# A change to a kernel

A Trainium2 kernel in raw Bass. Each change is traced through the code before it is run; then its result is given, and at the end why.

## The inputs

From the reference program:

~~~python
D_MODEL = 1024
BATCH = 1
SEQ = 512
DEPTH = 1
HEAD_DIM = 64
A_Q_HEADS = 8
A_KV_HEADS = 2
B_Q_HEADS = 8
B_KV_HEADS = 2
A_Q = A_Q_HEADS * HEAD_DIM
A_KV = A_KV_HEADS * HEAD_DIM
B_Q = B_Q_HEADS * HEAD_DIM
B_KV = B_KV_HEADS * HEAD_DIM
IN_COLS = A_Q + 2 * A_KV + B_Q + 2 * B_KV + 2 * D_MODEL
Q_BLOCK = 128
WINDOW = 128
GRID_W = 64
ROPE_THETA = 10000.0
N_EXPERTS = 32
TOP_K = 4
D_FF = 1024
SWIGLU_LIMIT = 7.0
SWIGLU_ALPHA = 1.702
MOE_BLOCK = 128
EPS = 1e-6
NEG_INF = -1e30
kernel_name = "hybrid_gated_gqa_window_sink_moe_encoder"
_drawn_inputs = setup_inputs
def setup_inputs(seed: int = 0) -> dict:
    key = jax.random.key(seed)
    ks = jax.random.split(key, 20)
    f32 = jnp.float32
    nrm = lambda k, shape: jax.random.normal(k, shape, dtype=f32)
    L, D, E, F = DEPTH, D_MODEL, N_EXPERTS, D_FF
    return {
        "x": nrm(ks[0], (BATCH, SEQ, D)),
        "g_mix": 1.0 + 0.02 * nrm(ks[1], (L, D)),
        "w_in": nrm(ks[2], (L, D, IN_COLS)) * D ** -0.5,
        "qa_norm": 1.0 + 0.02 * nrm(ks[3], (L, HEAD_DIM)),
        "ka_norm": 1.0 + 0.02 * nrm(ks[4], (L, HEAD_DIM)),
        "sink_b": 0.5 * nrm(ks[5], (L, B_Q_HEADS)),
        "w_branch_a": nrm(ks[6], (L, A_Q, D)) * A_Q ** -0.5,
        "w_branch_b": nrm(ks[7], (L, B_Q, D)) * B_Q ** -0.5,
        "w_out": nrm(ks[8], (L, D, D)) * D ** -0.5,
        "g_ffn": 1.0 + 0.02 * nrm(ks[9], (L, D)),
        "w_router": nrm(ks[10], (L, D, E)) * D ** -0.5,
        "b_router": 0.01 * nrm(ks[11], (L, E)),
        "w_gate_up": nrm(ks[12], (L, E, D, 2 * F)) * D ** -0.5,
        "b_gate_up": 0.01 * nrm(ks[13], (L, E, 2 * F)),
        "w_down": nrm(ks[14], (L, E, F, D)) * F ** -0.5,
        "b_down": 0.01 * nrm(ks[15], (L, E, D)),
        "g_final": 1.0 + 0.02 * nrm(ks[16], (D,)),
    }
def setup_inputs(seed=0):
    import zlib
    import numpy as np
    out = dict(_drawn_inputs(seed))
    spreads = {}
    factors = {'g_mix': 3.598,
     'qa_norm': 6.707,
     'ka_norm': 8.0,
     'sink_b': 64.0,
     'b_gate_up': 28.463,
     'b_down': 33.095,
     'g_final': 8.153,
     'g_ffn': 3.299,
     'b_router': 4.682}
    for name, (base, spread) in spreads.items():
        noise = np.random.default_rng([zlib.crc32(name.encode()), seed]).standard_normal(out[name].shape)
        drawn = base * np.exp(spread * noise) if base else spread * noise
        out[name] = __import__('jax').numpy.asarray(drawn.astype(out[name].dtype))
    for name, factor in factors.items():
        out[name] = (out[name] * factor).astype(out[name].dtype)
    return out
~~~

## The kernel

This version passes the check below. Parts that the changes do not touch are left out, as marked.

~~~python
import numpy as np
import concourse.bass as bass
from concourse import mybir
from contextlib import ExitStack
SEQ, D, HD = 512, 1024, 64
NT, KD = SEQ // 128, D // 128
E, FF, TOPK = 32, 1024, 4
CAP = 96
PASSES = -(-SEQ // CAP)
EPS = 1e-6
SLOT = 2048
NRAW = 8
NSPLIT = 6
NIN, NIN_SPLIT = 4, 3
NCH = 12
def encoder_block(nc, x, g_mix, w_in, qa_norm, ka_norm, sink_b, w_branch_a, w_branch_b, w_out, g_ffn, w_router,
                  b_router, w_gate_up, b_gate_up, w_down, b_down, g_final, rope, h2buf, acc, bias_parts, out):
    F32, BF16, I32, F32R = mybir.dt.float32, mybir.dt.bfloat16, mybir.dt.int32, mybir.dt.float32r
    ALU, ACT, AX = mybir.AluOpType, mybir.ActivationFunctionType, mybir.AxisListType
    NEG = -1e30
    ROWS = SEQ + CAP
    JOBS = 16
    SCALE = HD ** -0.5
    ctx = ExitStack()
    with ctx:
        def sb(name, shape, dt=F32):
            return ctx.enter_context(nc.sbuf_tensor(name, shape, dt))
        def sem(name):
            return ctx.enter_context(nc.semaphore(name))
        ARENA = (nc.sbuf_usable_end - 196 * 1024) // 32 * 32
        def at(name, kib, shape, dt=F32):
            return nc.alloc_sbuf_tensor_at(name, shape, dt, offset=ARENA + int(kib * 1024))
# ... lines 33 to 38 left out
        wr = at("w_router", 98, [128, KD, E])
# ... lines 40 to 42 left out
        xs = at("xs", 144, [128, NT, D])
# ... lines 44 to 56 left out
        mT, mT_lo = at("merged_T", 160, [128, KD, SEQ]), at("merged_T_lo", 160, [128, KD, SEQ], F32R)
        mT_hi = at("merged_T_hi", 120, [128, KD, SEQ], F32R)
        mtmp = at("mtmp", 184, [128, 2, 512])
        WO_RAW, WO_HI = (16, 24, 188, 48), (80, 88, 32, 40)
        wo = [at(f"w_out_{j}", WO_RAW[j], [128, SLOT]) for j in range(4)]
        wo_lo = [at(f"w_out_lo_{j}", WO_RAW[j], [128, SLOT], F32R) for j in range(4)]
        wo_hi = [at(f"w_out_hi_{j}", WO_HI[j], [128, SLOT], F32R) for j in range(4)]
        xn2_a, xn2_b = at("xn2_a", 136, [128, 2, D]), at("xn2_b", 176, [128, 2, D])
        xn2 = [(xn2_a, xn2_b)[c // 2][:, c % 2, :] for c in range(NT)]
        h2T = at("h2T", 104, [128, 2, KD, 128])
# ... lines 67 to 75 left out
        XT = at("XT", 178, [128, 2, KD, CAP], F32R)
# ... lines 77 to 87 left out
        tri = sb("tri", [128, 128], BF16)
        onesb = sb("onesb", [128, 128], BF16)
# ... lines 90 to 92 left out
        passoff = sb("passoff", [128, 8])
        idle_row = sb("idle_row", [128, 1])
        idle_neg = sb("idle_neg", [128, 1])
        feats = sb("feats", [128, NT, E, 6], BF16)
        shared = sb("shared", [128, 512])
        rp = shared[:, :].rearrange("p (c t n) -> p c t n", t=4, n=32)
        posx = shared[:, 0:128].rearrange("p (c e) -> p c e", e=E)
        ex = shared[:, 128:256].rearrange("p (c e) -> p c e", e=E)
# ... lines 101 to 103 left out
        brt = sb("brt", [128, E])
        gcol = sb("gcol", [128, KD])
        eps = sb("eps", [128, 1])
        warm = sb("warm", [128, 1])
# ... lines 108 to 115 left out
        lg = sb("lg", [128, NT, E])
# ... lines 117 to 119 left out
        mask = sb("mask", [128, NT, E], BF16)
        negl = sb("negl", [128, NT])
        gsum = sb("gsum", [128, NT])
        cmax = sb("cmax", [128, 1])
        over = sb("over", [128, 8])
        npass = sb("npass", [128, 1])
        items_i = sb("items_i", [128, 2], I32)
# ... lines 127 to 135 left out
        ps = ctx.enter_context(nc.psum_tensor("ps", [128, 8, 512], F32))
# ... lines 137 to 163 left out
        dve_step = sem("dve_step")
# ... lines 165 to 186 left out
        branch_ps = sem("branch_ps")
# ... lines 188 to 194 left out
        wo_hi_done = sem("wo_hi_done")
        wo_lo_done = sem("wo_lo_done")
        wout_ps = sem("wout_ps")
        x1_ready = sem("x1_ready")
# ... lines 199 to 205 left out
        logits_ps = sem("logits_ps")
        lg_ready = sem("lg_ready")
        ex_done = sem("ex_done")
        mask_ready = sem("mask_ready")
        pos_ps = sem("pos_ps")
        route_ready = sem("route_ready")
        items_ready = sem("items_ready")
# ... lines 213 to 242 left out
        def kp(ap):
            return ap.rearrange("(k p) n -> p k n", p=128)
        IN_CHUNKS, CHUNKS = 14, 18
        chunk_src = [kp(w_in[0, s * 512:(s + 1) * 512, g * 512:(g + 1) * 512]) for g in range(7) for s in range(2)]
        chunk_src += [kp(w[0, :, h * 512:(h + 1) * 512]) for h in range(2) for w in (w_branch_a, w_branch_b)]
        def blocks(t, width):
            return t.rearrange("p (k n) -> p k n", n=width)
        def expert_src(e, s):
            if s < 8:
                half, k2 = s // 4, s % 4
                w = w_gate_up[0, e, k2 * 256:(k2 + 1) * 256, :].rearrange("(p k) (t n) -> p (k t) n", k=2, t=2)
                return w[:, :, half * 512:(half + 1) * 512]
            return w_down[0, e, (s - 8) * 256:(s - 7) * 256, :].rearrange("(p k) n -> p (k n)", k=2)
        def raw_slot(i, s):
            n = (i * NCH + s + NRAW - 1) % NRAW
            return raw[:, n, :] if isinstance(n, int) else raw[:, bass.ds(n, 1), :].rearrange("p one n -> p (one n)")
        def load_expert(sp, i, s, e):
            dst = raw_slot(i, s)
            if s < 8:
                dst = dst.rearrange("p (a n) -> p a n", a=4)
            sp.dma_start(dst, expert_src(e, s)).then_inc(expert_in[s], 16)
        def expert_w(s, part, k, t):
            return split[:, s % NSPLIT, part, (2 * k + t) * 512:(2 * k + t + 1) * 512]
        def window(n):
            return [kb for kb in (n - 1, n, n + 1) if 0 <= kb < NT]
        WW = 384
        block = ctx.enter_context(nc.Block())
        @block.sync
        def _(sp):
# ... lines 272 to 279 left out
            def load_wo(j):
                sp.dma_start(blocks(wo[j][:, :], D), kp(w_out[0, j * 256:(j + 1) * 256, :])).then_inc(wo_in[j], 16)
            sp.wait_ge(pv_ps, JOBS)
            load_wo(2)
            sp.wait_ge(branch_ps, KD // 2)
            load_wo(0)
            load_wo(1)
            sp.wait_ge(merged, KD // 2)
            load_wo(3)
            sp.wait_ge(merged, KD)
            load_expert(sp, 0, 0, 0)
            sp.wait_ge(branches_used, 1)
            load_expert(sp, 0, 1, 0)
            load_expert(sp, 0, 2, 0)
            sp.wait_ge(wout_ps, 2 * NT)
            load_expert(sp, 0, 3, 0)
            sp.wait_ge(bias_stored, 16)
            sp.dma_start(bias_tab[0:96, :], bias_parts).then_inc(bias_back, 16)
            for s in range(4, NRAW):
                load_expert(sp, 0, s, 0)
            for s in range(NRAW, NCH):
                sp.wait_ge(ex_lo, s - NRAW + 1)
                load_expert(sp, 0, s, 0)
            sp.wait_ge(items_ready, 1)
            items = sp.value_load(items_i[0:1, 0:1], min_val=E, max_val=E * PASSES)
            with sp.Fori(1, items) as i:
                for s in range(NCH):
                    sp.wait_ge(ex_lo, i * NCH + s - NRAW + 1)
                    load_expert(sp, i, s, i % E)
            sp.wait_ge(scattered, items * 16)
            acc_v = acc[0:SEQ, :].rearrange("(c p) n -> c p n", p=128)
            out_v = out.rearrange("b (c p) n -> (b c) p n", p=128)
# ... lines 312 to 318 left out
        def _(pool):
# ... lines 320 to 370 left out
            def link(ins):
                chain[0] += 1
                ins.then_inc(pool_step, 1)
                pool.wait_ge(pool_step, chain[0])
            part1, part2 = slice(32, 64), slice(64, 96)
            link(g.tensor_copy(bias_new[0:96, :], bias32[0:96, :]))
# ... lines 377 to 380 left out
            g.tensor_copy(bias_new[part2, :], bias32[part2, :]).then_inc(bias_ready, 1)
            pool.wait_ge(bias_ready, 1)
            pool.dma_start(bias_parts, bias_new[0:96, :]).then_inc(bias_stored, 16)
            pool.wait_ge(rows_stored, 2 * NT * 16)
            pool.wait_ge(zeros_stored, 32)
            pool.wait_ge(items_ready, 1)
            items = pool.value_load(items_i[0:1, 0:1], min_val=E, max_val=E * PASSES)
            def gather():
                g.indirect_dma_start(out=xg, out_offset=None, in_=h2buf,
                                     in_offset=bass.IndirectOffsetOnAxis(ap=idx_g[:, 0:1], axis=0)
                                     ).then_inc(gathered, 16)
            pool.wait_ge(idx_ready, 1)
            gather()
            g.tensor_copy(idx_s[:, :], idx_g[:, :]).then_inc(idx_kept, 1)
            with pool.Fori(0, items) as i:
                pool.wait_ge(idx_ready, i + 2)
                pool.wait_ge(xt_ps, i + 1)
                pool.sem_inc(pool_past, 1)
                gather()
                pool.wait_ge(y_ready, 2 * i + 3)
                pool.wait_ge(idx_kept, i + 1)
                pool.sem_inc(pool_past, 1)
                g.indirect_dma_start(out=acc, out_offset=bass.IndirectOffsetOnAxis(ap=idx_s[:, 0:1], axis=0),
                                     in_=ysb, in_offset=None, compute_op=ALU.add).then_inc(scattered, 16)
                pool.wait_ge(scattered, 16 * i + 16)
                pool.sem_inc(pool_past, 1)
                g.tensor_copy(idx_s[:, :], idx_g[:, :]).then_inc(idx_kept, 1)
        @block.scalar
        def _(act):
# ... lines 410 to 424 left out
            def in_split_hi(n):
                if n >= IN_CHUNKS:
                    return
                act.wait_ge(chunk_in[n % NIN], 16 * (n // NIN + 1))
                if n >= NIN_SPLIT:
                    act.wait_ge(in_used, n - NIN_SPLIT + 1)
                a.activation(split[:, n % NIN_SPLIT, 0, :], raw[:, n % NIN, :], ACT.Copy).then_inc(in_hi, 1)
# ... lines 432 to 484 left out
            def exps(j):
                w = SEQ if j < 8 else WW
                act.wait_ge(negm_ready, j + 1)
                if j >= 2:
                    act.wait_ge(pT_ps, 4 * (j - 1))
                for n in range(4):
                    a.activation(probs[:, j % 2, n, 0:w], ps[:, n, 0:w], ACT.Exp, bias=negm[:, j % 2, n:n + 1],
                                 scale=SCALE, accum_out=psum_p[:, j % 2, n:n + 1]).then_inc(exps_done, 1)
                if j >= 8:
                    a.activation(esink[:, j % 2, :], negm[:, j % 2, :], ACT.Exp,
                                 bias=sink[:, j - 8:j - 7]).then_inc(esink_done, 1)
            def branch_hi(n):
                m = n % NIN
                act.wait_ge(chunk_in[m], 16 * (n // NIN + 1))
                a.activation(br_hi[:, m, :], raw[:, m, :], ACT.Copy).then_inc(br_hi_done, 1)
            def oT_b_hi(p):
                act.wait_ge(oT_out, 5 + p)
                a.activation(oTb_hi[:, p, :], oTb[:, p, :], ACT.Copy).then_inc(oT_hi, 1)
# ... lines 503 to 520 left out
            oT_b_hi(3)
            def wo_split_hi(j):
                act.wait_ge(wo_in[j], 16)
                a.activation(wo_hi[j][:, :], wo[j][:, :], ACT.Copy).then_inc(wo_hi_done, 1)
            for c in range(KD):
                act.wait_ge(merged, c + 1)
                a.activation(mT_hi[:, c, :], mT[:, c, :], ACT.Copy).then_inc(mT_hi_done, 1)
                if 3 <= c <= 5:
                    wo_split_hi((2, 0, 1)[c - 3])
            wo_split_hi(3)
            def h2T_half(c):
                act.wait_ge(h2T_ps, c + 1)
                if c >= 2:
                    act.wait_ge(logits_ps, c - 1)
                a.activation(h2T[:, c % 2, 0:4, :], ps[:, 0, :].rearrange("p (k n) -> p k n", n=128),
                             ACT.Copy).then_inc(h2T_a, 1)
            def ex_split_hi(i, s):
                act.wait_ge(expert_in[s], (i + 1) * 16)
                act.wait_ge(ex_used, i * NCH + s + 1)
                a.activation(split[:, s % NSPLIT, 0, :], raw_slot(i, s), ACT.Copy).then_inc(ex_hi, 1)
            act_v = acc[0:SEQ, :].rearrange("(c p) n -> c p n", p=128)
            h2_v = h2buf[0:SEQ, :].rearrange("(c p) n -> c p n", p=128)
            for c in range(NT):
                act.wait_ge(x1_ready, 2 * c + 2)
                act.dma_start(act_v[c], xs[:, c, :]).then_inc(rows_stored, 16)
                a.activation(xn2[c], xs[:, c, :], ACT.Square, accum_out=ss[:, c:c + 1]).then_inc(sq2_done, 1)
                act.wait_ge(sq2_done, c + 1)
                a.activation(ss[:, c:c + 1], ss[:, c:c + 1], ACT.Sqrt, bias=eps[:, 0:1],
                             scale=1.0 / D).then_inc(rt2_done, 1)
                if c == NT - 1:
                    h2T_half(c - 1)
                    ex_split_hi(0, 0)
                act.wait_ge(xn2_ready, c + 1)
                act.dma_start(h2_v[c], xn2[c]).then_inc(rows_stored, 16)
                if c != NT - 2:
                    h2T_half(c)
            ex_split_hi(0, 1)
            for c in range(NT):
                act.wait_ge(lg_ready, c + 1)
                a.activation(ex[:, c, :], lg[:, c, :], ACT.Exp, bias=negl[:, c:c + 1]).then_inc(ex_done, 1)
            act.wait_ge(logits_ps, NT)
            ex_split_hi(0, 2)
            ex_split_hi(0, 3)
            act.wait_ge(rows_stored, 2 * NT * 16)
            ex_split_hi(0, 4)
            ex_split_hi(0, 5)
            def rows_hi(n):
                act.wait_ge(xt_ps, n)
                for t in range(2):
                    last = a.activation(XT[:, 0, 4 * t:4 * t + 4, :],
                                        ps[:, t, 0:4 * CAP].rearrange("p (k n) -> p k n", n=CAP), ACT.Copy)
                last.then_inc(xt_hi, 1)
            def hidden_hi(half, n):
                act.wait_ge(hidT_ps, n)
                a.activation(hidT[:, 0, 4 * half:4 * half + 4, :],
                             ps[:, 6 + half, 0:4 * CAP].rearrange("p (k n) -> p k n", n=CAP),
                             ACT.Copy).then_inc(hidT_hi, 1)
# ... lines 578 to 620 left out
        def _(dve):
            v = nc.vector
            steps = [0]
            def link(ins):
                steps[0] += 1
                ins.then_inc(dve_step, 1)
                dve.wait_ge(dve_step, steps[0])
# ... lines 628 to 635 left out
            def in_split_lo(n):
                if n >= IN_CHUNKS:
                    return
                dve.wait_ge(in_hi, n + 1)
                v.tensor_tensor(split[:, n % NIN_SPLIT, 1, :], raw[:, n % NIN, :],
                                split[:, n % NIN_SPLIT, 0, :].bitcast(F32), ALU.subtract).then_inc(in_lo, 1)
# ... lines 642 to 689 left out
            def row_max(j):
                w = SEQ if j < 8 else WW
                dve.wait_ge(scores_ps, j + 1)
                if j:
                    dve.wait_ge(negm_ready, j)
                link(v.reduce_max(mx[:, :], ps[:, 0:4, 0:w], AX.X))
                if j < 8:
                    v.tensor_scalar(negm[:, j % 2, :], mx[:, :], -SCALE, None, ALU.mult).then_inc(negm_ready, 1)
                else:
                    link(v.tensor_scalar(mx[:, :], mx[:, :], SCALE, sink[:, j - 8:j - 7], ALU.mult, ALU.max))
                    v.tensor_scalar(negm[:, j % 2, :], mx[:, :], -1.0, None, ALU.mult).then_inc(negm_ready, 1)
# ... lines 701 to 714 left out
            def branch_lo(n):
                m = n % NIN
                dve.wait_ge(br_hi_done, n - IN_CHUNKS + 1)
                v.tensor_tensor(br_lo[:, m, :], raw[:, m, :], br_hi[:, m, :].bitcast(F32),
                                ALU.subtract).then_inc(br_lo_done, 1)
            def oT_b_lo(p):
                dve.wait_ge(oT_hi, 2 + p)
                v.tensor_tensor(oTb_lo[:, p, :], oTb[:, p, :], oTb_hi[:, p, :].bitcast(F32),
                                ALU.subtract).then_inc(oT_lo, 1)
            row_max(0)
            diagonals(0)
            for j in range(JOBS):
# ... lines 727 to 737 left out
                if j % 2:
                    dve.wait_ge(pv_ps, j + 1)
                    v.tensor_copy((oTa if j < 8 else oTb)[:, j // 2 % 4, :], ps[:, 7, :]).then_inc(oT_out, 1)
                if j < 4:
                    branch_lo(IN_CHUNKS + j)
                if j == 9:
                    dve.wait_ge(oT_hi, 1)
                    v.tensor_tensor(oTa_lo[:, :, :], oTa[:, :, :], oTa_hi[:, :, :].bitcast(F32),
                                    ALU.subtract).then_inc(oT_lo, 1)
                if j >= 11 and j % 2:
                    oT_b_lo((j - 11) // 2)
            oT_b_lo(3)
            def merge_lo(c):
                dve.wait_ge(mT_hi_done, c + 1)
                v.tensor_tensor(mT_lo[:, c, :], mT[:, c, :], mT_hi[:, c, :].bitcast(F32),
                                ALU.subtract).then_inc(mT_lo_done, 1)
            def wo_split_lo(n, j):
                dve.wait_ge(wo_hi_done, n + 1)
                v.tensor_tensor(wo_lo[j][:, :], wo[j][:, :], wo_hi[j][:, :].bitcast(F32),
                                ALU.subtract).then_inc(wo_lo_done, 1)
            for c in range(KD):
                dve.wait_ge(branch_ps, c + 1)
                b = (c % 2) * 2
                if c >= 2:
                    dve.wait_ge(merged, c - 1)
                v.tensor_tensor(mT[:, c, :], gT[:, c, :], ps[:, b, :], ALU.mult)
                link(v.tensor_tensor(mtmp[:, c % 2, :], gT[:, 8 + c, :], ps[:, b + 1, :], ALU.mult))
                v.tensor_tensor(mT[:, c, :], mT[:, c, :], mtmp[:, c % 2, :], ALU.add).then_inc(merged, 1)
                merge_lo(c)
                if 3 <= c <= 5:
                    wo_split_lo(c - 3, (2, 0, 1)[c - 3])
            wo_split_lo(3, 3)
            def residual(c):
                for t in range(2):
                    n = 2 * c + t
                    dve.wait_ge(wout_ps, n + 1)
                    half = xs[:, c, t * 512:(t + 1) * 512]
                    v.tensor_tensor(half, half, ps[:, 4 + n % 4, :], ALU.add).then_inc(x1_ready, 1)
            def norm(c):
                dve.wait_ge(rt2_done, c + 1)
                if c == 0:
                    dve.wait_ge(late_in, 32)
                link(v.reciprocal(rstd[:, c:c + 1], ss[:, c:c + 1]))
                v.scalar_tensor_tensor(out=xn2[c], in0=xs[:, c, :], scalar=rstd[:, c:c + 1], in1=gffn[:, :],
                                       op0=ALU.mult, op1=ALU.mult).then_inc(xn2_ready, 1)
            def h2_out(c):
                dve.wait_ge(h2T_ps, c + 1)
                if c >= 2:
                    dve.wait_ge(logits_ps, c - 1)
                v.tensor_copy(h2T[:, c % 2, 4:8, :],
                              ps[:, 1, :].rearrange("p (k n) -> p k n", n=128)).then_inc(h2T_d, 1)
            def choose(c):
                dve.wait_ge(logits_ps, c + 1)
                link(v.tensor_tensor(lg[:, c, :], ps[:, 2, c * E:(c + 1) * E], brt[:, :], ALU.add))
                if c:
                    dve.wait_ge(mask_ready, c)
                link(v.max(m8[:, :], lg[:, c, :]))
                v.tensor_scalar(negl[:, c:c + 1], m8[:, 0:1], -1.0, None, ALU.mult).then_inc(lg_ready, 1)
                link(v.tensor_copy(m8x[:, 0:TOPK], m8[:, 0:TOPK]))
                link(v.match_replace(out=repl[:, :], in_to_replace=m8x[:, :], in_values=lg[:, c, :],
                                     imm_value=-3e38))
                v.tensor_scalar(mask[:, c, :], repl[:, :], -3e38, None, ALU.is_equal).then_inc(mask_ready, 1)
            def softmax():
                dve.wait_ge(ex_done, NT)
                dve.wait_ge(mask_ready, NT)
                link(v.tensor_tensor(ex[:, :, :], ex[:, :, :], mask[:, :, :], ALU.mult))
                link(v.tensor_reduce(gsum[:, :], ex[:, :, :], AX.X, ALU.add))
                link(v.reciprocal(gsum[:, :], gsum[:, :]))
                link(v.tensor_tensor(ex[:, :, :], ex[:, :, :], gsum[:, :].unsqueeze(2).to_broadcast([128, NT, E]),
                                     ALU.mult))
                for part in range(3, 6):
                    link(v.tensor_copy(feats[:, :, :, part], ex[:, :, :]))
                    if part < 5:
                        link(v.tensor_tensor(ex[:, :, :], ex[:, :, :], feats[:, :, :, part], ALU.subtract))
            def ex_split_lo(i, s):
                dve.wait_ge(ex_hi, i * NCH + s + 1)
                v.tensor_tensor(split[:, s % NSPLIT, 1, :], raw_slot(i, s), split[:, s % NSPLIT, 0, :].bitcast(F32),
                                ALU.subtract).then_inc(ex_lo, 1)
            link(v.memset(m8x[:, :], 3e38))
            residual(0)
            norm(0)
            residual(1)
            norm(1)
            h2_out(0)
            residual(2)
            norm(2)
            choose(0)
            h2_out(1)
            residual(3)
            h2_out(2)
            norm(3)
            choose(1)
            ex_split_lo(0, 0)
            choose(2)
            h2_out(3)
            ex_split_lo(0, 1)
            choose(3)
            dve.wait_ge(pos_ps, 1)
            link(v.scalar_tensor_tensor(out=posx[:, :, :], in0=ps[:, 3, 0:128].rearrange("p (c e) -> p c e", e=E),
                                        scalar=1024.0, in1=mask[:, :, :], op0=ALU.add, op1=ALU.mult))
            v.tensor_scalar(posx[:, :, :], posx[:, :, :], -1024.0, None, ALU.add).then_inc(route_ready, 1)
            link(v.reduce_max(cmax[:, :], ps[:, 3, 128:160], AX.X))
            link(v.tensor_scalar(over[:, 0:PASSES - 1], passoff[:, 1:PASSES], cmax[:, 0:1], None, ALU.is_lt))
            link(v.tensor_reduce(npass[:, :], over[:, 0:PASSES - 1], AX.X, ALU.add))
            link(v.tensor_scalar(npass[:, :], npass[:, :], 1.0, float(E), ALU.add, ALU.mult))
            v.tensor_scalar(items_i[:, 1:2], npass[:, :], -1.0, None, ALU.add)
            v.tensor_copy(items_i[:, 0:1], npass[:, :]).then_inc(items_ready, 1)
            dve.wait_ge(items_ready, 1)
            last_item = dve.value_load(items_i[0:1, 1:2], min_val=E - 1, max_val=E * PASSES - 1)
            dve.wait_ge(route_ready, 1)
            softmax()
            base = steps[0]
            def serve(i, n_link):
                e, b = i % E, i // E
                v.tensor_scalar(tgt[:, :], posx[:, :, bass.ds(e, 1)].rearrange("p c one -> p (c one)"),
                                passoff[:, bass.ds(b, 1)], None, ALU.subtract).then_inc(dve_step, 1)
                dve.wait_ge(dve_step, n_link)
                v.tensor_tensor(onehot, iota_cap[:, :].unsqueeze(1).to_broadcast([128, NT, CAP]),
                                tgt[:, :].unsqueeze(2).to_broadcast([128, NT, CAP]),
                                ALU.is_equal).then_inc(onehot_ready, 1)
            def index(n, n_link, n_ready=None):
                dve.wait_ge(idx_done, n)
                v.tensor_copy(f6[:, :], idx_ps).then_inc(dve_step, 1)
                dve.wait_ge(dve_step, n_link)
                if n_ready is not None:
                    dve.wait_ge(idx_ready, n_ready)
                v.tensor_reduce(s1[:, :], f6[:, 0:2], AX.X, ALU.add)
                v.tensor_tensor(s2[:, :], f6[:, 2:3], idle_neg[0:CAP, :], ALU.mult).then_inc(dve_step, 1)
                dve.wait_ge(dve_step, n_link + 1)
                v.scalar_tensor_tensor(out=idx_g[:, :], in0=s2[:, :], scalar=idle_row[0:CAP, 0:1], in1=s1[:, :],
                                       op0=ALU.add, op1=ALU.add).then_inc(idx_ready, 1)
            def rows_lo(n):
                dve.wait_ge(xt_hi, n)
                for t in range(2):
                    last = v.tensor_tensor(XT[:, 1, 4 * t:4 * t + 4, :],
                                           ps[:, t, 0:4 * CAP].rearrange("p (k n) -> p k n", n=CAP),
                                           XT[:, 0, 4 * t:4 * t + 4, :].bitcast(F32), ALU.subtract)
                last.then_inc(xt_lo, 1)
            def hidden_lo(half, n):
                dve.wait_ge(hidT_hi, n)
                v.tensor_tensor(hidT[:, 1, 4 * half:4 * half + 4, :],
                                ps[:, 6 + half, 0:4 * CAP].rearrange("p (k n) -> p k n", n=CAP),
                                hidT[:, 0, 4 * half:4 * half + 4, :].bitcast(F32),
                                ALU.subtract).then_inc(hidT_lo, 1)
            serve(0, base + 1)
            index(1, base + 2)
            for s in range(2, 5):
                ex_split_lo(0, s)
            rows_lo(1)
            ex_split_lo(0, 5)
            PER = 7
# ... lines 889 to 947 left out
        def _(pe):
            t_ = nc.tensor
            mm = t_.matmul
            def mm_split(dst, lhsT, rhs, start, stop):
                mm(dst, lhsT(0), rhs(0), start=start, stop=False)
                mm(dst, lhsT(0), rhs(1), start=False, stop=False)
                return mm(dst, lhsT(1), rhs(0), start=False, stop=stop)
# ... lines 955 to 977 left out
                        def w(part, lo=0, hi=512):
                            at = (k % 4) * 512
                            return split[:, m % NIN_SPLIT, part, at + lo:at + hi]
# ... lines 981 to 1083 left out
            pe.sem_inc(ex_used, 1)
            def out_part(n, j):
                c, t = n // 2, n % 2
                if j == 0 and n >= 4:
                    pe.wait_ge(x1_ready, n - 3)
                for k in (2 * j, 2 * j + 1):
                    pe.wait_ge(mT_lo_done, k + 1)
                    at = (k % 2) * D + t * 512
                    last = mm_split(ps[:, 4 + n % 4, :], lambda p: (mT_hi, mT_lo)[p][:, k, c * 128:(c + 1) * 128],
                                    lambda p: (wo_hi, wo_lo)[p][j][:, at:at + 512],
                                    start=(k == 0), stop=(k == KD - 1))
                if j == 3:
                    last.then_inc(wout_ps, 1)
            def out_proj(c):
                for t in range(2):
                    for j in range(4):
                        out_part(2 * c + t, j)
            def h2_transpose(c):
                pe.wait_ge(xn2_ready, c + 1)
                if c:
                    pe.wait_ge(h2T_a, c)
                    pe.wait_ge(h2T_d, c)
                for k in range(KD):
                    last = t_.transpose(ps[:, k // 4, (k % 4) * 128:(k % 4 + 1) * 128],
                                        xn2[c][:, k * 128:(k + 1) * 128], ident[:, :])
                last.then_inc(h2T_ps, 1)
            def router(c):
                pe.wait_ge(h2T_a, c + 1)
                pe.wait_ge(h2T_d, c + 1)
                if c:
                    pe.wait_ge(lg_ready, c)
                for k in range(KD):
                    last = mm(ps[:, 2, c * E:(c + 1) * E], h2T[:, c % 2, k, :], wr[:, k, :],
                              start=(k == 0), stop=(k == KD - 1))
                last.then_inc(logits_ps, 1)
            for j in range(4):
                pe.wait_ge(wo_lo_done, (2, 3, 3, 4)[j])
                for n in range(4):
                    out_part(n, j)
            h2_transpose(0)
            out_proj(2)
            router(0)
            h2_transpose(1)
            out_proj(3)
            pe.wait_ge(wout_ps, 2 * NT)
            pe.sem_inc(ex_used, NSPLIT - 1)
            h2_transpose(2)
# ... lines 1131 to 1134 left out
            for c in range(NT):
                pe.wait_ge(mask_ready, c + 1)
                for d in range(c + 1):
                    mm(ps[:, 3, c * E:(c + 1) * E], (tri if d == c else onesb)[:, :], mask[:, d, :],
                       start=(d == 0), stop=(d == c))
            for d in range(NT):
                last = mm(ps[:, 3, 128:128 + E], onesb[:, :], mask[:, d, :], start=(d == 0), stop=(d == NT - 1))
            last.then_inc(pos_ps, 1)
            def slots(i, n):
                pe.wait_ge(onehot_ready, n)
                pe.wait_ge(hidT_lo, 2 * i - 1)
                for c in range(NT):
                    last = mm(idx_ps, onehot[:, c, :],
                              feats[:, c, bass.ds(i % E, 1), :].rearrange("p one f -> p (one f)"),
                              start=(c == 0), stop=(c == NT - 1))
                last.then_inc(idx_done, 1)
            def rows_in(n):
                pe.wait_ge(gathered, n * 16)
                for k in range(KD):
                    last = t_.transpose(ps[:, k // 4, (k % 4) * CAP:(k % 4 + 1) * CAP],
                                        xg[:, (k // 2) * 256 + k % 2:(k // 2 + 1) * 256:2], ident[0:CAP, 0:CAP])
                last.then_inc(xt_ps, 1)
            pe.wait_ge(items_ready, 1)
            items = pe.value_load(items_i[0:1, 0:1], min_val=E, max_val=E * PASSES)
            pe.wait_ge(onehot_ready, 1)
            for c in range(NT):
                last = mm(idx_ps, onehot[:, c, :], feats[:, c, 0, :], start=(c == 0), stop=(c == NT - 1))
            last.then_inc(idx_done, 1)
            rows_in(1)
            pe.wait_ge(bias_back, 16)
            pe.sem_inc(down_begun, 1)
            pe.sem_inc(hidT_ps, 1)
            with pe.Fori(0, items) as i:
                def hidden_T(half):
                    pe.wait_ge(hid_ready, 2 * i + half + 2)
                    if half:
                        pe.wait_ge(idx_ready, i + 2)
                    for k in range(4):
                        last = t_.transpose(ps[:, 6 + half, k * CAP:(k + 1) * CAP],
                                            hid[:, half * 512 + (k // 2) * 256 + k % 2:
                                                half * 512 + (k // 2 + 1) * 256:2],
                                            ident[0:CAP, 0:CAP])
                    last.then_inc(hidT_ps, 1)
# ... lines 1178 to 1216 left out
_INS = ['x', 'g_mix', 'w_in', 'qa_norm', 'ka_norm', 'sink_b', 'w_branch_a', 'w_branch_b', 'w_out', 'g_ffn', 'w_router',
        'b_router', 'w_gate_up', 'b_gate_up', 'w_down', 'b_down', 'g_final']
def rope_tables():
    grid = 64
    t = np.arange(SEQ)
    inv_ax = np.float32(10000.0) ** (-np.arange(0, HD // 2, 2, dtype=np.float32) / np.float32(HD // 2))
    inv_1d = np.float32(10000.0) ** (-np.arange(0, HD, 2, dtype=np.float32) / np.float32(HD))
    row, col = (t // grid).astype(np.float32), (t % grid).astype(np.float32)
    ax = np.concatenate([row[:, None] * inv_ax, col[:, None] * inv_ax], axis=-1).astype(np.float32)
    d1 = (t.astype(np.float32)[:, None] * inv_1d).astype(np.float32)
    return np.stack([np.cos(ax), np.sin(ax), np.cos(d1), np.sin(d1)], axis=1).astype(np.float32)
def kernel(**inputs):
# ... lines 1229 to 1233 left out
    for name in _INS:
        a = np.ascontiguousarray(inputs[name])
        arrays[f"in_{name}"] = a
        args.append(nc.dram_tensor(f"in_{name}", a.shape, mybir.dt.from_np(a.dtype), kind="ExternalInput").ap())
    tables = rope_tables()
    arrays["rope_tables"] = tables
    args.append(nc.dram_tensor("rope_tables", tables.shape, f32, kind="ExternalInput").ap())
    args.append(nc.dram_tensor("h2_rows", (SEQ + CAP, D), f32, kind="Internal").ap())
    args.append(nc.dram_tensor("sum_rows", (SEQ + CAP, D), f32, kind="Internal").ap())
    args.append(nc.dram_tensor("bias_parts", (E * 3, 3 * D), mybir.dt.bfloat16, kind="Internal").ap())
    args.append(nc.dram_tensor("out", (1, SEQ, D), f32, kind="ExternalOutput").ap())
# ... lines 1245 to 1248 left out
~~~

## The check

Each version is built for the chip and then run in the instruction-level simulator with its race detector on. The run must end, and the outputs must be finite and agree with the reference within bounds. A version can fail by a data race, a semaphore race, a deadlock, NaN or inf, wrong values, a read of memory that it has not written, or a refusal by the build. The simulator fills memory that was never written with NaN and refuses most reads of bytes that still belong to an earlier tile.

## Change 1, to the kernel above

~~~diff
--- before.py
+++ after.py
@@ -57,7 +57,7 @@
         mT, mT_lo = at("merged_T", 160, [128, KD, SEQ]), at("merged_T_lo", 160, [128, KD, SEQ], F32R)
         mT_hi = at("merged_T_hi", 120, [128, KD, SEQ], F32R)
         mtmp = at("mtmp", 184, [128, 2, 512])
-        WO_RAW, WO_HI = (16, 24, 188, 48), (80, 88, 32, 40)
+        WO_RAW, WO_HI = (16, 24, 188, 32), (80, 88, 112, 40)
         wo = [at(f"w_out_{j}", WO_RAW[j], [128, SLOT]) for j in range(4)]
         wo_lo = [at(f"w_out_lo_{j}", WO_RAW[j], [128, SLOT], F32R) for j in range(4)]
         wo_hi = [at(f"w_out_hi_{j}", WO_HI[j], [128, SLOT], F32R) for j in range(4)]
@@ -254,7 +254,7 @@
                 return w[:, :, half * 512:(half + 1) * 512]
             return w_down[0, e, (s - 8) * 256:(s - 7) * 256, :].rearrange("(p k) n -> p (k n)", k=2)
         def raw_slot(i, s):
-            n = (i * NCH + s + NRAW - 1) % NRAW
+            n = (i * NCH + s + NRAW - 2) % NRAW
             return raw[:, n, :] if isinstance(n, int) else raw[:, bass.ds(n, 1), :].rearrange("p one n -> p (one n)")
         def load_expert(sp, i, s, e):
             dst = raw_slot(i, s)
@@ -286,13 +286,13 @@
             load_wo(1)
             sp.wait_ge(merged, KD // 2)
             load_wo(3)
+            load_expert(sp, 0, 0, 0)
             sp.wait_ge(merged, KD)
-            load_expert(sp, 0, 0, 0)
+            load_expert(sp, 0, 1, 0)
             sp.wait_ge(branches_used, 1)
-            load_expert(sp, 0, 1, 0)
             load_expert(sp, 0, 2, 0)
+            load_expert(sp, 0, 3, 0)
             sp.wait_ge(wout_ps, 2 * NT)
-            load_expert(sp, 0, 3, 0)
             sp.wait_ge(bias_stored, 16)
             sp.dma_start(bias_tab[0:96, :], bias_parts).then_inc(bias_back, 16)
             for s in range(4, NRAW):
@@ -383,8 +383,6 @@
             pool.dma_start(bias_parts, bias_new[0:96, :]).then_inc(bias_stored, 16)
             pool.wait_ge(rows_stored, 2 * NT * 16)
             pool.wait_ge(zeros_stored, 32)
-            pool.wait_ge(items_ready, 1)
-            items = pool.value_load(items_i[0:1, 0:1], min_val=E, max_val=E * PASSES)
             def gather():
                 g.indirect_dma_start(out=xg, out_offset=None, in_=h2buf,
                                      in_offset=bass.IndirectOffsetOnAxis(ap=idx_g[:, 0:1], axis=0)
@@ -392,6 +390,8 @@
             pool.wait_ge(idx_ready, 1)
             gather()
             g.tensor_copy(idx_s[:, :], idx_g[:, :]).then_inc(idx_kept, 1)
+            pool.wait_ge(items_ready, 1)
+            items = pool.value_load(items_i[0:1, 0:1], min_val=E, max_val=E * PASSES)
             with pool.Fori(0, items) as i:
                 pool.wait_ge(idx_ready, i + 2)
                 pool.wait_ge(xt_ps, i + 1)
@@ -525,8 +525,10 @@
             for c in range(KD):
                 act.wait_ge(merged, c + 1)
                 a.activation(mT_hi[:, c, :], mT[:, c, :], ACT.Copy).then_inc(mT_hi_done, 1)
-                if 3 <= c <= 5:
-                    wo_split_hi((2, 0, 1)[c - 3])
+                if c in (4, 5):
+                    wo_split_hi(c - 4)
+            act.wait_ge(branch_ps, KD)
+            wo_split_hi(2)
             wo_split_hi(3)
             def h2T_half(c):
                 act.wait_ge(h2T_ps, c + 1)
@@ -540,24 +542,38 @@
                 a.activation(split[:, s % NSPLIT, 0, :], raw_slot(i, s), ACT.Copy).then_inc(ex_hi, 1)
             act_v = acc[0:SEQ, :].rearrange("(c p) n -> c p n", p=128)
             h2_v = h2buf[0:SEQ, :].rearrange("(c p) n -> c p n", p=128)
-            for c in range(NT):
+            def root(c):
                 act.wait_ge(x1_ready, 2 * c + 2)
                 act.dma_start(act_v[c], xs[:, c, :]).then_inc(rows_stored, 16)
                 a.activation(xn2[c], xs[:, c, :], ACT.Square, accum_out=ss[:, c:c + 1]).then_inc(sq2_done, 1)
                 act.wait_ge(sq2_done, c + 1)
                 a.activation(ss[:, c:c + 1], ss[:, c:c + 1], ACT.Sqrt, bias=eps[:, 0:1],
                              scale=1.0 / D).then_inc(rt2_done, 1)
-                if c == NT - 1:
-                    h2T_half(c - 1)
-                    ex_split_hi(0, 0)
+            def store_rows(c):
                 act.wait_ge(xn2_ready, c + 1)
                 act.dma_start(h2_v[c], xn2[c]).then_inc(rows_stored, 16)
-                if c != NT - 2:
-                    h2T_half(c)
-            ex_split_hi(0, 1)
-            for c in range(NT):
+            def top_exp(c):
                 act.wait_ge(lg_ready, c + 1)
                 a.activation(ex[:, c, :], lg[:, c, :], ACT.Exp, bias=negl[:, c:c + 1]).then_inc(ex_done, 1)
+            root(0)
+            root(1)
+            store_rows(0)
+            store_rows(1)
+            root(2)
+            h2T_half(0)
+            store_rows(2)
+            h2T_half(1)
+            ex_split_hi(0, 0)
+            root(3)
+            h2T_half(2)
+            a.activation(warm[:, :], eps[:, :], ACT.Exp)
+            store_rows(3)
+            top_exp(0)
+            top_exp(1)
+            top_exp(2)
+            h2T_half(3)
+            ex_split_hi(0, 1)
+            top_exp(3)
             act.wait_ge(logits_ps, NT)
             ex_split_hi(0, 2)
             ex_split_hi(0, 3)
@@ -751,8 +767,8 @@
                 dve.wait_ge(mT_hi_done, c + 1)
                 v.tensor_tensor(mT_lo[:, c, :], mT[:, c, :], mT_hi[:, c, :].bitcast(F32),
                                 ALU.subtract).then_inc(mT_lo_done, 1)
-            def wo_split_lo(n, j):
-                dve.wait_ge(wo_hi_done, n + 1)
+            def wo_split_lo(j):
+                dve.wait_ge(wo_hi_done, j + 1)
                 v.tensor_tensor(wo_lo[j][:, :], wo[j][:, :], wo_hi[j][:, :].bitcast(F32),
                                 ALU.subtract).then_inc(wo_lo_done, 1)
             for c in range(KD):
@@ -764,15 +780,15 @@
                 link(v.tensor_tensor(mtmp[:, c % 2, :], gT[:, 8 + c, :], ps[:, b + 1, :], ALU.mult))
                 v.tensor_tensor(mT[:, c, :], mT[:, c, :], mtmp[:, c % 2, :], ALU.add).then_inc(merged, 1)
                 merge_lo(c)
-                if 3 <= c <= 5:
-                    wo_split_lo(c - 3, (2, 0, 1)[c - 3])
-            wo_split_lo(3, 3)
-            def residual(c):
-                for t in range(2):
-                    n = 2 * c + t
-                    dve.wait_ge(wout_ps, n + 1)
-                    half = xs[:, c, t * 512:(t + 1) * 512]
-                    v.tensor_tensor(half, half, ps[:, 4 + n % 4, :], ALU.add).then_inc(x1_ready, 1)
+                if c in (4, 5):
+                    wo_split_lo(c - 4)
+            wo_split_lo(2)
+            wo_split_lo(3)
+            def residual(n):
+                c, t = n // 2, n % 2
+                dve.wait_ge(wout_ps, n + 1)
+                half = xs[:, c, t * 512:(t + 1) * 512]
+                v.tensor_tensor(half, half, ps[:, 4 + n % 4, :], ALU.add).then_inc(x1_ready, 1)
             def norm(c):
                 dve.wait_ge(rt2_done, c + 1)
                 if c == 0:
@@ -788,7 +804,7 @@
                               ps[:, 1, :].rearrange("p (k n) -> p k n", n=128)).then_inc(h2T_d, 1)
             def choose(c):
                 dve.wait_ge(logits_ps, c + 1)
-                link(v.tensor_tensor(lg[:, c, :], ps[:, 2, c * E:(c + 1) * E], brt[:, :], ALU.add))
+                link(v.tensor_tensor(lg[:, c, :], ps[:, 2 + c % 2, c * E:(c + 1) * E], brt[:, :], ALU.add))
                 if c:
                     dve.wait_ge(mask_ready, c)
                 link(v.max(m8[:, :], lg[:, c, :]))
@@ -797,56 +813,50 @@
                 link(v.match_replace(out=repl[:, :], in_to_replace=m8x[:, :], in_values=lg[:, c, :],
                                      imm_value=-3e38))
                 v.tensor_scalar(mask[:, c, :], repl[:, :], -3e38, None, ALU.is_equal).then_inc(mask_ready, 1)
-            def softmax():
-                dve.wait_ge(ex_done, NT)
-                dve.wait_ge(mask_ready, NT)
-                link(v.tensor_tensor(ex[:, :, :], ex[:, :, :], mask[:, :, :], ALU.mult))
-                link(v.tensor_reduce(gsum[:, :], ex[:, :, :], AX.X, ALU.add))
-                link(v.reciprocal(gsum[:, :], gsum[:, :]))
-                link(v.tensor_tensor(ex[:, :, :], ex[:, :, :], gsum[:, :].unsqueeze(2).to_broadcast([128, NT, E]),
-                                     ALU.mult))
+            def softmax(c0, c1):
+                dve.wait_ge(ex_done, c1)
+                dve.wait_ge(mask_ready, c1)
+                exs, total = ex[:, c0:c1, :], gsum[:, c0:c1]
+                link(v.tensor_tensor(exs, exs, mask[:, c0:c1, :], ALU.mult))
+                link(v.tensor_reduce(total, exs, AX.X, ALU.add))
+                link(v.reciprocal(total, total))
+                link(v.tensor_tensor(exs, exs, total.unsqueeze(2).to_broadcast([128, c1 - c0, E]), ALU.mult))
                 for part in range(3, 6):
-                    link(v.tensor_copy(feats[:, :, :, part], ex[:, :, :]))
+                    link(v.tensor_copy(feats[:, c0:c1, :, part], exs))
                     if part < 5:
-                        link(v.tensor_tensor(ex[:, :, :], ex[:, :, :], feats[:, :, :, part], ALU.subtract))
+                        link(v.tensor_tensor(exs, exs, feats[:, c0:c1, :, part], ALU.subtract))
             def ex_split_lo(i, s):
                 dve.wait_ge(ex_hi, i * NCH + s + 1)
                 v.tensor_tensor(split[:, s % NSPLIT, 1, :], raw_slot(i, s), split[:, s % NSPLIT, 0, :].bitcast(F32),
                                 ALU.subtract).then_inc(ex_lo, 1)
             link(v.memset(m8x[:, :], 3e38))
-            residual(0)
+            for n in range(4):
+                residual(n)
             norm(0)
-            residual(1)
             norm(1)
+            residual(4)
+            residual(5)
             h2_out(0)
-            residual(2)
             norm(2)
+            residual(6)
             choose(0)
             h2_out(1)
-            residual(3)
+            ex_split_lo(0, 0)
+            residual(7)
             h2_out(2)
             norm(3)
             choose(1)
-            ex_split_lo(0, 0)
             choose(2)
             h2_out(3)
-            ex_split_lo(0, 1)
+            softmax(0, 3)
             choose(3)
             dve.wait_ge(pos_ps, 1)
             link(v.scalar_tensor_tensor(out=posx[:, :, :], in0=ps[:, 3, 0:128].rearrange("p (c e) -> p c e", e=E),
                                         scalar=1024.0, in1=mask[:, :, :], op0=ALU.add, op1=ALU.mult))
             v.tensor_scalar(posx[:, :, :], posx[:, :, :], -1024.0, None, ALU.add).then_inc(route_ready, 1)
-            link(v.reduce_max(cmax[:, :], ps[:, 3, 128:160], AX.X))
-            link(v.tensor_scalar(over[:, 0:PASSES - 1], passoff[:, 1:PASSES], cmax[:, 0:1], None, ALU.is_lt))
-            link(v.tensor_reduce(npass[:, :], over[:, 0:PASSES - 1], AX.X, ALU.add))
-            link(v.tensor_scalar(npass[:, :], npass[:, :], 1.0, float(E), ALU.add, ALU.mult))
-            v.tensor_scalar(items_i[:, 1:2], npass[:, :], -1.0, None, ALU.add)
-            v.tensor_copy(items_i[:, 0:1], npass[:, :]).then_inc(items_ready, 1)
-            dve.wait_ge(items_ready, 1)
-            last_item = dve.value_load(items_i[0:1, 1:2], min_val=E - 1, max_val=E * PASSES - 1)
+            softmax(3, 4)
             dve.wait_ge(route_ready, 1)
-            softmax()
-            base = steps[0]
+            first = steps[0]
             def serve(i, n_link):
                 e, b = i % E, i // E
                 v.tensor_scalar(tgt[:, :], posx[:, :, bass.ds(e, 1)].rearrange("p c one -> p (c one)"),
@@ -879,9 +889,19 @@
                                 ps[:, 6 + half, 0:4 * CAP].rearrange("p (k n) -> p k n", n=CAP),
                                 hidT[:, 0, 4 * half:4 * half + 4, :].bitcast(F32),
                                 ALU.subtract).then_inc(hidT_lo, 1)
-            serve(0, base + 1)
-            index(1, base + 2)
-            for s in range(2, 5):
+            serve(0, first + 1)
+            index(1, first + 2)
+            steps[0] = first + 3
+            link(v.reduce_max(cmax[:, :], ps[:, 3, 128:160], AX.X))
+            link(v.tensor_scalar(over[:, 0:PASSES - 1], passoff[:, 1:PASSES], cmax[:, 0:1], None, ALU.is_lt))
+            link(v.tensor_reduce(npass[:, :], over[:, 0:PASSES - 1], AX.X, ALU.add))
+            link(v.tensor_scalar(npass[:, :], npass[:, :], 1.0, float(E), ALU.add, ALU.mult))
+            v.tensor_scalar(items_i[:, 1:2], npass[:, :], -1.0, None, ALU.add)
+            v.tensor_copy(items_i[:, 0:1], npass[:, :]).then_inc(items_ready, 1)
+            dve.wait_ge(items_ready, 1)
+            last_item = dve.value_load(items_i[0:1, 1:2], min_val=E - 1, max_val=E * PASSES - 1)
+            base = steps[0] - 3
+            for s in range(1, 5):
                 ex_split_lo(0, s)
             rows_lo(1)
             ex_split_lo(0, 5)
@@ -1094,10 +1114,9 @@
                                     start=(k == 0), stop=(k == KD - 1))
                 if j == 3:
                     last.then_inc(wout_ps, 1)
-            def out_proj(c):
-                for t in range(2):
-                    for j in range(4):
-                        out_part(2 * c + t, j)
+            def out_half(n):
+                for j in range(4):
+                    out_part(n, j)
             def h2_transpose(c):
                 pe.wait_ge(xn2_ready, c + 1)
                 if c:
@@ -1110,21 +1129,23 @@
             def router(c):
                 pe.wait_ge(h2T_a, c + 1)
                 pe.wait_ge(h2T_d, c + 1)
-                if c:
-                    pe.wait_ge(lg_ready, c)
+                if c >= 2:
+                    pe.wait_ge(lg_ready, c - 1)
                 for k in range(KD):
-                    last = mm(ps[:, 2, c * E:(c + 1) * E], h2T[:, c % 2, k, :], wr[:, k, :],
+                    last = mm(ps[:, 2 + c % 2, c * E:(c + 1) * E], h2T[:, c % 2, k, :], wr[:, k, :],
                               start=(k == 0), stop=(k == KD - 1))
                 last.then_inc(logits_ps, 1)
             for j in range(4):
-                pe.wait_ge(wo_lo_done, (2, 3, 3, 4)[j])
+                pe.wait_ge(wo_lo_done, j + 1)
                 for n in range(4):
                     out_part(n, j)
+            out_half(4)
+            out_half(5)
             h2_transpose(0)
-            out_proj(2)
+            out_half(6)
             router(0)
             h2_transpose(1)
-            out_proj(3)
+            out_half(7)
             pe.wait_ge(wout_ps, 2 * NT)
             pe.sem_inc(ex_used, NSPLIT - 1)
             h2_transpose(2)
@@ -1154,12 +1175,12 @@
                     last = t_.transpose(ps[:, k // 4, (k % 4) * CAP:(k % 4 + 1) * CAP],
                                         xg[:, (k // 2) * 256 + k % 2:(k // 2 + 1) * 256:2], ident[0:CAP, 0:CAP])
                 last.then_inc(xt_ps, 1)
-            pe.wait_ge(items_ready, 1)
-            items = pe.value_load(items_i[0:1, 0:1], min_val=E, max_val=E * PASSES)
             pe.wait_ge(onehot_ready, 1)
             for c in range(NT):
                 last = mm(idx_ps, onehot[:, c, :], feats[:, c, 0, :], start=(c == 0), stop=(c == NT - 1))
             last.then_inc(idx_done, 1)
+            pe.wait_ge(items_ready, 1)
+            items = pe.value_load(items_i[0:1, 0:1], min_val=E, max_val=E * PASSES)
             rows_in(1)
             pe.wait_ge(bias_back, 16)
             pe.sem_inc(down_begun, 1)
~~~

### Trace

Step 1. The hunks, in order.
- WO_RAW/WO_HI: `w_out_3` and `w_out_lo_3` move from 48 to 32 KiB; `w_out_hi_2` moves from 32 to 112 KiB. Each is 8 KiB.
- `raw_slot` rotates by one: NRAW - 2.
- sync: expert chunks 0, 1 and 3 load one wait earlier.
- pool: the `items_ready` wait and the load follow the first gather.
- scalar: the w_out split order becomes 0, 1, 2, 3, with a `branch_ps` wait before 2; the norm section is reordered; a `warm` Exp is added; the exps are interleaved.
- vector: `wo_split_lo` indexing; `residual` goes by half; `choose` reads bank 2 + c % 2; `softmax` is split by chunk; the pass count comes after serve/index; `base` changes.
- tensor: `out_half`; `router` writes bank 2 + c % 2 with a weaker `lg_ready` wait; the `items` load moves after the first index matmuls.

Step 2. w_out memory. Does `w_out_hi_2` at 112..120 KiB meet a neighbour? `h2T` is 2·8·128·4 = 8 KiB at 104..112, and `merged_T_hi` starts at 120, so it fits between them. Earlier tenants of 112 are in omitted lines; `act.wait_ge(branch_ps, KD)` puts every branch matmul before the write. `w_out_3` at 32..40 takes the bytes of the old `w_out_hi_2`, which was also written only after `merged` >= 4; the new load waits `merged, KD // 2`. `w_out_hi_3` at 40 is disjoint from it. No fault in the printed lines.

Step 3. Raw slots. Chunk s goes to slot (s + 6) % 8: s=0 to 6, 1 to 7, 2 to 0, 3 to 1, 4 to 2, 7 to 5. The base of `raw` is omitted. Slot by slot against the old code: 7 is still loaded after `merged` 8, 0 and 1 after `branches_used`, 2 to 5 after `wout_ps` 8. Slot 6 is now loaded after `merged` 4; if `raw` starts at 0 that is 48..56, where the old `w_out_3` was loaded after the same wait. Chunk 8 reuses slot 6 under `ex_lo` 1, which is chunk 0's final split; chunk 11 reuses slot 1 under `ex_lo` 4. The rotation is consistent.

Step 4. w_out split counts. ACT gives `wo_hi_done` in order 0, 1, 2, 3. DVE waits j + 1 and PE waits `wo_lo_done` j + 1. These agree.

Step 5. Can the norm section deadlock? PE's first loop gives `wout_ps` 1..4, so DVE runs residual(0..3) and `x1_ready` is 4. ACT's root(0) and root(1) pass, and norms 0 and 1 follow. out_half(4) and out_half(5) need `x1_ready` 1 and 2. Residuals 4 and 5 release root(2), which stands before h2T_half(0); DVE's h2_out(0) needs only the PE transpose. Then norm(2), residual(6) after out_half(6), and choose(0) after router(0). ACT's ex_split_hi(0, 0) needs `ex_used` 1, which PE gave before the projection, and ex_split_lo(0, 0) follows. Residual 7 gives `x1_ready` 8 for root(3). PE lines 1131 to 1134 are omitted; chunks 1 to 3 of `router` and transpose 3 must lie there, since `logits_ps` reaches NT and no printed call makes them. With router(2) before router(3), top_exp(2) meets `lg_ready` 3 before h2T_half(3). No cycle is seen.

Step 6. Softmax split. softmax(0, 3) waits `ex_done` 3 and `mask_ready` 3, which top_exp(0..2) and choose(0..2) give. ACT later writes only `ex[:, 3, :]`, and softmax(3, 4) waits `ex_done` 4. All slices of `feats` are written before serve(0), whose `onehot_ready` releases PE's read of them. Closed.

Step 7. `dve_step` counts. serve takes first + 1, index takes first + 2 and first + 3, and `steps[0] = first + 3`. Four links bring it to first + 7, and `base = steps[0] - 3` is first + 4, so base + 3 equals the current count, as it did after the old serve and index. Closed. `ex_split_lo` still runs in order 0, 1, 2, 3, 4, 5.

Step 8. Moved `items` loads. Pool's gather still waits for `rows_stored`, `zeros_stored` and `idx_ready` 1. DVE needs only `idx_done` 1 before computing `npass`, and PE sends that before waiting for `items_ready`. No cycle. The `warm` Exp reads `eps`, which this engine already reads as the Sqrt bias; nothing printed reads `warm`.

Step 9. Logit banks. `mm(ps[:, 2 + c % 2, c * E:(c + 1) * E], ...)` puts chunk 0 in bank 2 at columns 0..31, chunk 1 in bank 3 at 32..63, chunk 2 in bank 2 at 64..95 and chunk 3 in bank 3 at 96..127. router(2) waits `lg_ready` 1, so choose(0) has finished with bank 2. router(3) waits `lg_ready` 2, so choose(1) has finished with bank 3. router(1) needs no wait, because its bank differs from that of choose(0). Among the routers the alternation holds.

Step 10. Bank 3 is also the positions' bank: `mm(ps[:, 3, c * E:(c + 1) * E], ...)`. What orders the first of these after the last logit read? The printed loop has `pe.wait_ge(mask_ready, c + 1)`. At c = 0 it needs 1, given by choose(0); at c = 1 it needs 2; at c = 2 it needs 3. Only c = 3 waits for `mask_ready` 4, which follows choose(3).
So after router(3), PE may write columns 0..31 of bank 3 at once. DVE's choose(3) waits `logits_ps` 4, given by router(3)'s last matmul, and then reads `ps[:, 3, 96:128]`. That read and PE's position matmuls for c = 0, 1, 2 have no wait between them. router(3)'s own `lg_ready` 2 does not cover choose(3).

Step 11. Is it harmless because the columns differ? The Trainium skill's page on PSUM says that two engines on one bank and quadrant collide even at disjoint columns, that the hardware does not arbitrate, and that guarding must be by bank. Both accesses span 128 partitions, hence all four quadrants. The bytes themselves stay: a start flag clears written-bits, not data, and columns 96..127 are overwritten only at c = 3 after `mask_ready` 4. So wrong values are not forced, but the bank conflict is.
In the old code the logits were all in bank 2, so positions in bank 3 could run beside any `choose`; the change removes that separation. Four omitted lines precede the loop, and three routers and one transpose account for four calls; a wait for `lg_ready` 4 among them cannot be excluded but is not shown.

Step 12. Later bank 3 reads. `posx` and `cmax` follow `pos_ps` 1, the last position matmul. The moved `cmax` read comes after index(1); the bank of `idx_ps` is omitted, but PE's first index matmuls are finished by `idx_done` 1, and its item loop waits `items_ready`, which follows `cmax`. Nothing further here.

Step 13. Weighing. Memory moves, counts and queue orders close as far as printed. The one open place is choose(3)'s read of bank 3 against the position matmuls for c = 0 to 2, unordered on every schedule the printed waits allow. The forecast is a PSUM bank conflict reported as a data race, the doubt being the omitted lines 1131 to 1134.

Verdict before the run: it fails with a data race (chance of passing: 14 in 100).

### Result

The version failed with a data race.

~~~text
PsumBankConflict: PSUM bank conflict (core 0): DVE READ(ps) and the earlier PE WRITE(ps) both use PSUM bank 3, partitions 0-31, and nothing orders them: the earlier instruction is PE instruction #1655 and engine DVE is only synchronized with PE instructions through #1649.
Prior Instruction I-4748 :  PE Matmult out=[dt.float32@ps_set+1600:[[4096, 128], [1, 32]]] in=[dt.bfloat16@mask_set+64:[[128, 128], [1, 32]], dt.bfloat16@tri_set:[[128, 128], [1, 128]]] start_tensor_calc=False stop_tensor_calc=True tile_size=(128, 128) tile_position=(0, 0) 
Current Instruction I-2173 : DVE TensorTensor wait:S[logits_ps]>=4 out=[dt.float32@lg_set+96:[[128, 128], [1, 32]]] in=[dt.float32@ps_set+1632:[[4096, 128], [1, 32]], dt.float32@brt_set:[[32, 128], [1, 32]]] op=AluOpType.add  update:S[dve_step]++1
~~~

## Trying a fix

Step 10 found it: DVE's read at `ps_set+1632` is `choose(3)` at bank 3, column 96, and PE #1655's write at 1600 is the c = 2 position matmul. The repair holds the position loop until `lg_ready` is 4, past that read; the two logit banks stay.

~~~diff
--- before.py
+++ after.py
@@ -1154,4 +1154,5 @@
             h2_transpose(3)
             router(3)
+            pe.wait_ge(lg_ready, NT)
             for c in range(NT):
                 pe.wait_ge(mask_ready, c + 1)
~~~

`choose(3)` links its bank 3 read before it raises `lg_ready` to 4, so every position matmul now follows the read. The new wait closes no cycle: `choose(3)` needs `logits_ps` 4 and earlier masks, and `pos_ps` is awaited only afterwards. The later `cmax` and `posx` reads follow `pos_ps`. The remaining risk is a fault further on, among the moved `items` loads, the rotated raw slots and the new `base`, which this stop may have hidden. Chance of passing: 82 in 100.

The patched version passed the check.

The run confirms that `lg_ready` 4 before the loop closes the race and that the run ends with outputs within bounds; it was not run on a chip. The patch cures the fault. It gives up the overlap of the position matmuls for c = 0 to 2 with the start of `choose(3)`, and makes the loop's waits for `mask_ready` 1 to 3 redundant. Waiting for `mask_ready` NT there would also order the read, only later.

## Why change 1 failed

The deciding rule is the one on the Trainium skill's PSUM page: two engines may not be unordered on one bank and quadrant, even at disjoint columns. Before the change all logits lay in bank 2, with positions and totals in bank 3, so the same loop waits sufficed. By that page a chip raises an error where the two accesses fall together in time, and colliding reads mostly return wrong data.

The trace in hindsight. Step 10 decided it, with step 11 supplying the bank rule. Steps 2, 3, 5, 11 and 12 rested partly on left-out lines: earlier tenants at 112 KiB, the base of `raw`, the calls before the positions loop, and the bank of `idx_ps`. The result settles the doubt in step 11: no wait for `lg_ready` 4 in those lines protected `choose(3)`. The patched version keeps the logit banks, moved buffers, slot rotation, queue orders and `dve_step` counts and passes, so the check found no fault in these parts.

To carry over. When a PSUM tile is spread over a second bank, list the other users of that bank and check that waits order each pair of accesses by two engines that share a quadrant of it, even where their columns are disjoint. A wait that sufficed while the banks were separate may cover only the earlier chunks.
